# Rebalancing ScalarE, VectorE and TensorE work around the mixer's output projection and the end of the dense FFN

A Trainium2 kernel in raw Bass, reviewed for correctness before it was run.

## The reference

~~~python
import jax, jax.numpy as jnp
from jax import lax
import numpy as np
D_MODEL = 1024
BATCH = 1
SEQ = 256
DEPTH = 2
RET_HEADS = 4
RET_DK = 64
RET_DV = 128
FOX_HEADS = 4
FOX_DH = 64
MEM_HEADS = 4
MEM_DH = 64
MEM_LEN = 256
D_MIX = RET_HEADS * RET_DV + FOX_HEADS * FOX_DH + MEM_HEADS * MEM_DH
RET_CHUNK = 128
Q_BLOCK = 128
D_FF = 2752
N_EXPERTS = 8
TOP_K = 2
ROPE_BASE = 10000.0
EPS = 1e-6
N_DENSE = (DEPTH + 1) // 2
N_MOE = DEPTH // 2
IN_SPLIT = (RET_HEADS * RET_DK, RET_HEADS * RET_DK, RET_HEADS * RET_DV, RET_HEADS * RET_DV,
            FOX_HEADS * FOX_DH, FOX_HEADS * FOX_DH, FOX_HEADS * FOX_DH, FOX_HEADS,
            MEM_HEADS * MEM_DH)
IN_COLS = sum(IN_SPLIT)
kernel_name = "hybrid_retention_fox_memory_moe_trunk"
def rms_norm(x, g):
    xf = x.astype(jnp.float32)
    y = xf * lax.rsqrt(jnp.mean(xf * xf, axis=-1, keepdims=True) + EPS)
    return (y * g.astype(jnp.float32)).astype(x.dtype)
def rope(x, pos):
    half = x.shape[-1] // 2
    inv_freq = ROPE_BASE ** (-jnp.arange(half, dtype=jnp.float32) / half)
    ang = pos[:, None] * inv_freq[None, :]
    cos = jnp.cos(ang)[:, None, :]
    sin = jnp.sin(ang)[:, None, :]
    xf = x.astype(jnp.float32)
    x1, x2 = xf[..., :half], xf[..., half:]
    return jnp.concatenate([x1 * cos - x2 * sin, x2 * cos + x1 * sin], axis=-1).astype(x.dtype)
def retention(q, k, v):
    B, S, H, dk = q.shape
    dv = v.shape[-1]
    C = RET_CHUNK
    N = S // C
    log_g = jnp.log(1.0 - 2.0 ** (-5.0 - jnp.arange(H, dtype=jnp.float32)))
    def chunks(t):
        return t.astype(jnp.float32).reshape(B, N, C, H, t.shape[-1]).transpose(0, 3, 1, 2, 4)
    qc = chunks(q) * (dk ** -0.5)
    kc = chunks(k)
    vc = chunks(v)
    idx = jnp.arange(C, dtype=jnp.float32)
    diff = idx[:, None] - idx[None, :]
    dmat = jnp.where(diff >= 0, jnp.exp(log_g[:, None, None] * jnp.maximum(diff, 0.0)), 0.0)
    scores = jnp.einsum('bhnid,bhnjd->bhnij', qc, kc) * dmat[None, :, None]
    intra = jnp.einsum('bhnij,bhnje->bhnie', scores, vc)
    k_decay = jnp.exp(log_g[:, None] * (C - 1.0 - idx))
    kv = jnp.einsum('bhncd,bhnce->bhnde', kc * k_decay[None, :, None, :, None], vc)
    chunk_decay = jnp.exp(log_g * C)[None, :, None, None]
    def step(state, kv_n):
        return state * chunk_decay + kv_n, state
    _, prev = lax.scan(step, jnp.zeros((B, H, dk, dv), jnp.float32), jnp.moveaxis(kv, 2, 0))
    prev = jnp.moveaxis(prev, 0, 2)
    q_decay = jnp.exp(log_g[:, None] * (idx + 1.0))
    cross = jnp.einsum('bhncd,bhnde->bhnce', qc * q_decay[None, :, None, :, None], prev)
    out = intra + cross
    return out.transpose(0, 2, 3, 1, 4).reshape(B, S, H, dv)
def forgetting_attention(q, k, v, log_f):
    B, S, H, d = q.shape
    NB = S // Q_BLOCK
    scale = d ** -0.5
    c = lax.cumsum(log_f, axis=1).transpose(0, 2, 1)
    qh = q.transpose(0, 2, 1, 3)
    kh = k.transpose(0, 2, 1, 3)
    vh = v.transpose(0, 2, 1, 3)
    q_blocks = qh.reshape(B, H, NB, Q_BLOCK, d).transpose(2, 0, 1, 3, 4)
    c_blocks = c.reshape(B, H, NB, Q_BLOCK).transpose(2, 0, 1, 3)
    k_pos = jnp.arange(S)
    def block(args):
        qb, cb, i = args
        s = jnp.einsum('bhqd,bhkd->bhqk', qb, kh).astype(jnp.float32) * scale
        s = s + (cb[..., :, None] - c[:, :, None, :])
        q_pos = i * Q_BLOCK + jnp.arange(Q_BLOCK)
        s = jnp.where(k_pos[None, :] <= q_pos[:, None], s, -jnp.inf)
        p = jax.nn.softmax(s, axis=-1)
        return jnp.einsum('bhqk,bhkd->bhqd', p.astype(vh.dtype), vh)
    out = lax.map(block, (q_blocks, c_blocks, jnp.arange(NB)))
    return out.transpose(1, 0, 3, 2, 4).reshape(B, S, H, d)
def memory_attention(q, mk, mv):
    d = q.shape[-1]
    s = jnp.einsum('bshd,bmhd->bhsm', q, mk).astype(jnp.float32) * (d ** -0.5)
    p = jax.nn.softmax(s, axis=-1)
    return jnp.einsum('bhsm,bmhd->bshd', p.astype(mv.dtype), mv)
def hybrid_mixer(h, mem, w_in, forget_bias, fox_q_g, fox_k_g, mem_q_g, mem_k_g,
                 mem_norm_g, w_mem_kv, out_norm_g, w_out):
    B, S, _ = h.shape
    M = mem.shape[1]
    pos = jnp.arange(S, dtype=jnp.float32)
    proj = h @ w_in
    cuts = tuple(int(i) for i in np.cumsum(IN_SPLIT)[:-1])
    rq, rk, rv, rg, fq, fk, fv, ff, mq = jnp.split(proj, cuts, axis=-1)
    rq = rope(rq.reshape(B, S, RET_HEADS, RET_DK), pos)
    rk = rope(rk.reshape(B, S, RET_HEADS, RET_DK), pos)
    ret = retention(rq, rk, rv.reshape(B, S, RET_HEADS, RET_DV))
    fq = rms_norm(fq.reshape(B, S, FOX_HEADS, FOX_DH), fox_q_g)
    fk = rms_norm(fk.reshape(B, S, FOX_HEADS, FOX_DH), fox_k_g)
    log_f = jax.nn.log_sigmoid((ff + forget_bias).astype(jnp.float32))
    fox = forgetting_attention(fq, fk, fv.reshape(B, S, FOX_HEADS, FOX_DH), log_f)
    mkv = rms_norm(mem, mem_norm_g) @ w_mem_kv
    mk, mv = jnp.split(mkv, 2, axis=-1)
    mk = rms_norm(mk.reshape(B, M, MEM_HEADS, MEM_DH), mem_k_g)
    mv = mv.reshape(B, M, MEM_HEADS, MEM_DH)
    mq = rms_norm(mq.reshape(B, S, MEM_HEADS, MEM_DH), mem_q_g)
    memo = memory_attention(mq, mk, mv)
    g_ret, g_fox, g_mem = jnp.split(out_norm_g, (RET_HEADS * RET_DV, RET_HEADS * RET_DV + FOX_HEADS * FOX_DH))
    ret_o = rms_norm(ret.astype(h.dtype), g_ret.reshape(RET_HEADS, RET_DV)).reshape(B, S, -1) * jax.nn.silu(rg)
    fox_o = rms_norm(fox, g_fox.reshape(FOX_HEADS, FOX_DH)).reshape(B, S, -1)
    mem_o = rms_norm(memo, g_mem.reshape(MEM_HEADS, MEM_DH)).reshape(B, S, -1)
    y = jnp.concatenate([ret_o, fox_o.astype(ret_o.dtype), mem_o.astype(ret_o.dtype)], axis=-1)
    return (y @ w_out).astype(h.dtype)
def swiglu(h, w_gate, w_up, w_down):
    return (jax.nn.silu(h @ w_gate) * (h @ w_up)) @ w_down
def moe_ffn(h, router_w, wg, wu, wd):
    B, S, D = h.shape
    t = h.reshape(B * S, D)
    logits = (t @ router_w).astype(jnp.float32)
    top_vals, top_idx = lax.top_k(logits, TOP_K)
    gates = jax.nn.softmax(top_vals, axis=-1)
    combine = jnp.sum(jax.nn.one_hot(top_idx, N_EXPERTS, dtype=jnp.float32) * gates[..., None], axis=1)
    y = jnp.zeros((B * S, D), jnp.float32)
    for e in range(N_EXPERTS):
        y = y + combine[:, e:e + 1] * swiglu(t, wg[e], wu[e], wd[e]).astype(jnp.float32)
    return y.astype(h.dtype).reshape(B, S, D)
def setup_inputs(seed: int = 0) -> dict:
    key = jax.random.key(seed)
    ks = jax.random.split(key, 22)
    f32 = jnp.float32
    def w(k, shape, fan_in):
        return jax.random.normal(k, shape, f32) * (fan_in ** -0.5)
    def gain(k, shape):
        return 1.0 + 0.02 * jax.random.normal(k, shape, f32)
    return {
        "x": jax.random.normal(ks[0], (BATCH, SEQ, D_MODEL), f32),
        "mem": jax.random.normal(ks[1], (BATCH, MEM_LEN, D_MODEL), f32),
        "attn_norm_g": gain(ks[2], (DEPTH, D_MODEL)),
        "w_in": w(ks[3], (DEPTH, D_MODEL, IN_COLS), D_MODEL),
        "forget_bias": jax.random.uniform(ks[4], (DEPTH, FOX_HEADS), f32, minval=1.0, maxval=3.0),
        "fox_q_norm_g": gain(ks[5], (DEPTH, FOX_DH)),
        "fox_k_norm_g": gain(ks[6], (DEPTH, FOX_DH)),
        "mem_q_norm_g": gain(ks[7], (DEPTH, MEM_DH)),
        "mem_k_norm_g": gain(ks[8], (DEPTH, MEM_DH)),
        "mem_norm_g": gain(ks[9], (DEPTH, D_MODEL)),
        "w_mem_kv": w(ks[10], (DEPTH, D_MODEL, 2 * MEM_HEADS * MEM_DH), D_MODEL),
        "out_norm_g": gain(ks[11], (DEPTH, D_MIX)),
        "w_out": w(ks[12], (DEPTH, D_MIX, D_MODEL), D_MIX),
        "ffn_norm_g": gain(ks[13], (DEPTH, D_MODEL)),
        "dense_w_gate": w(ks[14], (N_DENSE, D_MODEL, D_FF), D_MODEL),
        "dense_w_up": w(ks[15], (N_DENSE, D_MODEL, D_FF), D_MODEL),
        "dense_w_down": w(ks[16], (N_DENSE, D_FF, D_MODEL), D_FF),
        "router_w": w(ks[17], (N_MOE, D_MODEL, N_EXPERTS), D_MODEL),
        "expert_w_gate": w(ks[18], (N_MOE, N_EXPERTS, D_MODEL, D_FF), D_MODEL),
        "expert_w_up": w(ks[19], (N_MOE, N_EXPERTS, D_MODEL, D_FF), D_MODEL),
        "expert_w_down": w(ks[20], (N_MOE, N_EXPERTS, D_FF, D_MODEL), D_FF),
    }
def reference(x, mem, attn_norm_g, w_in, forget_bias, fox_q_norm_g, fox_k_norm_g, mem_q_norm_g,
              mem_k_norm_g, mem_norm_g, w_mem_kv, out_norm_g, w_out, ffn_norm_g, dense_w_gate,
              dense_w_up, dense_w_down, router_w, expert_w_gate, expert_w_up, expert_w_down):
    for l in range(DEPTH):
        h = rms_norm(x, attn_norm_g[l])
        x = x + hybrid_mixer(h, mem, w_in[l], forget_bias[l], fox_q_norm_g[l], fox_k_norm_g[l],
                             mem_q_norm_g[l], mem_k_norm_g[l], mem_norm_g[l], w_mem_kv[l],
                             out_norm_g[l], w_out[l])
        h = rms_norm(x, ffn_norm_g[l])
        j = l // 2
        if l % 2 == 0:
            x = x + swiglu(h, dense_w_gate[j], dense_w_up[j], dense_w_down[j])
        else:
            x = x + moe_ffn(h, router_w[j], expert_w_gate[j], expert_w_up[j], expert_w_down[j])
    return x
_drawn_inputs = setup_inputs
def setup_inputs(seed=0):
    import zlib
    import numpy as np
    out = dict(_drawn_inputs(seed))
    spreads = {}
    factors = {'fox_k_norm_g': 4.857, 'mem_k_norm_g': 2.827}
    for name, (base, spread) in spreads.items():
        noise = np.random.default_rng([zlib.crc32(name.encode()), seed]).standard_normal(out[name].shape)
        drawn = base * np.exp(spread * noise) if base else spread * noise
        out[name] = __import__('jax').numpy.asarray(drawn.astype(out[name].dtype))
    for name, factor in factors.items():
        out[name] = (out[name] * factor).astype(out[name].dtype)
    return out
~~~

## The kernel before

This version passed the check below.

Parts that the change does not touch are left out, as marked.

~~~python
from contextlib import ExitStack
import numpy as np
import concourse.bass as bass
from concourse import mybir
F32 = mybir.dt.float32
F32R = mybir.dt.float32r
BF16 = mybir.dt.bfloat16
I32 = mybir.dt.int32
U32 = mybir.dt.uint32
ACT = mybir.ActivationFunctionType
ALU = mybir.AluOpType
AX = mybir.AxisListType
P = 128
SEQ, D = 256, 1024
NB = SEQ // P
KT = D // P
DEPTH = 2
RH, RDV = 4, 128
DH = 64
H = 4
QK = H * DH
EPS = 1e-6
SCALE = DH ** -0.5
D_FF = 2752
E_ = 8
W = 512
LAST = D_FF - (D_FF // W - 1) * W
CH = [W] * (D_FF // W - 1) + [-(-LAST // 256) * 128, LAST - -(-LAST // 256) * 128]
C0 = [sum(CH[:c]) for c in range(len(CH))]
assert all(256 < n <= W for n in CH)
NCH = len(CH)
RAW, SPLIT = 9, 3
SLOT = 2080
LPC = 6
assert (LPC * NCH) % RAW == 0 and RAW % SPLIT == 0
NEG = -1e30
RQ, RV, RG, FQ, FV, FF, MQ = 0, 512, 1024, 1536, 2048, 2304, 2308
G_ATT, G_FFN, G_OUT, G_MEM = 0, 16, 32, 48
G_FQ, G_FK, G_MQ, G_MK = 64, 66, 68, 70
BIAS, ROUT = 72, 80
NPAR = ROUT + KT * E_
T_ID = 0
T_DEC = T_ID + P
T_COS = T_DEC + 4 * SEQ
T_SIN = T_COS + NB * 32
T_TRI = T_SIN + NB * 32
T_ONE = T_TRI + P
T_MASK = T_ONE + P
T_IOTA = T_MASK + P
NTAB = T_IOTA + P
AR_AUG, AR_FV, AR_RQK, AR_RV = 0, 1056, 1568, 2592
AR_FT, AR_MQT, AR_PF, AR_PT = 3616, 5664, 6176, 8224
NAR = AR_PT + 1536
HEAD_AT = [0, 2, 1, 3]
# ... lines 55 to 69 left out
LOADS = loads_of_trunk()
MOE0 = len(LOADS)
MOE_LOADS = E_ * NCH * LPC
LAYER_LOADS = 14
# ... lines 74 to 76 left out
def build(nc, x, mem, w_in, w_mem_kv, w_out, dwg, dwu, dwd, ewg, ewu, ewd, par, tab, out):
    with ExitStack() as ctx:
        def sb(name, shape, dt=F32):
            return ctx.enter_context(nc.sbuf_tensor(name, shape, dt))
        sems = {}
        def sem(name):
            if name not in sems:
                sems[name] = ctx.enter_context(nc.semaphore("s_" + name))
# ... lines 85 to 117 left out
        ps = ctx.enter_context(nc.psum_tensor("ps", [P, 8, W], F32))
        with nc.sbuf_tensor("arena", [P, NAR], F32) as arena:
# ... lines 120 to 193 left out
        PAIR = 2 * NCH * LPC
# ... lines 195 to 201 left out
        def landed(eng, n, it=0):
            eng.wait_ge(sem(f"landed{n % RAW}"), counted(16 * (n // RAW + 1), it, PAIR // RAW * 16))
        def used(eng, n, it=0):
            eng.wait_ge(sem("weights_used"), counted(n + 1, it))
        def split_hi(eng, n, shape, it=0):
# ... lines 207 to 210 left out
            eng.activation(whi[0:rows, n % SPLIT, 0:k * cols], raw[0:rows, n % RAW, 0:k * cols],
                           ACT.Copy).then_inc(sem("hi_ready"), 1)
        def split_lo(eng, n, shape, it=0):
            eng.wait_ge(sem("hi_ready"), counted(n + 1, it))
# ... lines 215 to 243 left out
        FLUSH = [ffn_shape("down", NCH - 1, h) for h in range(2)]
        TURNS = {"mem0": 0, "mem1": 1, "att0": 2, "out0": 3, "ffn0": 4, "att1": 5, "out1": 6, "ffn1": 7}
        TURNED = {name: i for i, name in enumerate(n for n in TURNS if n != "mem1")}
        X_ADDED = {"ffn0": 0, "att1": NB, "ffn1": 2 * NB}
        SCALED = {"att0": 0, "ffn0": 1, "att1": 2, "ffn1": 3}
        UNITS = [(u % NB, u // NB) for u in range(2 * NB)]
# ... lines 250 to 255 left out
        GAIN = {"mem0": G_MEM, "mem1": G_MEM + KT, "att0": G_ATT, "att1": G_ATT + KT, "out0": G_OUT,
                "out1": G_OUT + KT, "ffn0": G_FFN, "ffn1": G_FFN + KT}
        SQ = {name: i for i, name in enumerate(
            ("fqk0", "mq0", "mk", "fo0", "ro0", "mo0", "fqk1", "mq1", "fo1", "ro1", "mo1"))}
        DENSE_UNITS = NB * NCH
# ... lines 261 to 304 left out
        def _(pe):
# ... lines 306 to 312 left out
            def stat(b, k):
                return sthi[:, b, k, :], stlo[:, b, k, :]
            def turn(name, units=range(4)):
                for u in units:
                    b, half = UNITS[u]
# ... lines 318 to 325 left out
                    elif half == 0:
                        pe.wait_ge(sem("ret_rows"), NB * int(name[-1]) + b + 1)
                    else:
                        pe.wait_ge(sem("mem_rows"), NB * int(name[-1]) + b + 1)
# ... lines 330 to 357 left out
            def mixer(l, n):
# ... lines 359 to 381 left out
                transposes(lambda i: ps[:, 2 + i // 4, (i % 4) * P:(i % 4 + 1) * P],
                           [rqk[:, b, c * P:(c + 1) * P] for c in range(4) for b in range(NB)])\
                    .then_inc(sem("r_turned"), 1)
                pe.wait_ge(sem("f_T"), 2 * v)
# ... lines 386 to 446 left out
                for b in range(NB):
                    for h in range(RH):
                        a = HEAD_AT[h]
                        dst = ps[:, b, h * RDV:(h + 1) * RDV]
                        last = pe.matmul(dst, rpT0[:, a, b * P:(b + 1) * P], rval[:, 0, h * RDV:(h + 1) * RDV],
                                         start=True, stop=(b == 0))
                        if b:
                            last = pe.matmul(dst, rpT1[:, a, :], rval[:, 1, h * RDV:(h + 1) * RDV], start=False, stop=True)
                last.then_inc(sem("r_valued"), 1)
                for b in range(NB):
                    pe.wait_ge(sem("m_exp"), NB * l + b + 1)
                    transposes(lambda i: ps[:, 2 + 2 * b + i // 4, (i % 4) * P:(i % 4 + 1) * P],
                               [pm[b][:, HEAD_AT[h], j * P:(j + 1) * P] for h in range(H) for j in range(NB)])\
                        .then_inc(sem("m_pturned"), 1)
                pe.wait_ge(sem("m_pT"), NB * v)
                for b in range(NB):
                    for h in range(H):
                        dst = ps[:, 6, b * QK + h * DH:b * QK + (h + 1) * DH]
                        for j in range(NB):
                            last = pe.matmul(dst, mpT[b][:, 2 * h + j, :], mval[:, l, j, h * DH:(h + 1) * DH],
                                             start=(j == 0), stop=(j == NB - 1))
                last.then_inc(sem("m_valued"), 1)
                for q in range(4):
                    m = n + 10 + q
                    if q % 2 == 0:
                        turn(f"out{l}", range(q, q + 2))
                    pe.wait_ge(sem("lo_ready"), m + 1)
                    for b in range(NB):
                        turned_in(f"out{l}", NB * (q // 2) + b)
                        for k in range(2):
                            for half in range(2):
                                last = product(ps[:, 2 * b + half, :], P, stat(b, 2 * q + k), m, k, 2, D,
                                               half * W, (half + 1) * W, start=(q == 0 and k == 0), stop=(q == 3 and k == 1))
                        if q == 3 and b == 0:
                            last.then_inc(sem("block_summed"), 1)
                    last.then_inc(sem("weights_used"), 1)
            def widths(kind, n, it, c, h, nb, par, bank, unit, fresh=None):
                pe.wait_ge(sem("lo_ready"), counted(n + 1, it))
                for b in range(nb):
                    if fresh:
                        turned_in(fresh, NB * h + b)
                    if h == 0 and unit + b >= nb:
                        pe.wait_ge(sem("silu_done" if kind == "gate" else "hidden_ready"),
                                   counted(unit + b - nb + 1, it, 2 * NCH))
                    for k in range(4):
                        last = product(ps[:, bank + b, 0:CH[c]], P, stat(b if nb > 1 else par, 4 * h + k), n, k, 4,
                                       CH[c], 0, CH[c], start=(h == 0 and k == 0), stop=(h == 1 and k == 3))
# ... lines 494 to 519 left out
            mixer(0, IN0)
            turn("ffn0")
            n = DENSE0
            for c in range(NCH):
# ... lines 524 to 542 left out
            for h in range(2):
                down(n + h, 0, NCH - 1, h, NB, NB * (NCH - 1), False, True)
            turn("att1")
            mixer(1, IN1)
            turn("ffn1")
            pe.wait_ge(sem("router_lo"), 1)
            for k in range(KT):
# ... lines 550 to 657 left out
        def _(act):
# ... lines 659 to 663 left out
            def step(n):
                ahead(split_hi, act, n)
            def turn(name, units=range(4)):
                hi, _ = stationary(name)
                for u in units:
                    b, half = UNITS[u]
                    act.wait_ge(sem("turn_scaled"), 4 * TURNS[name] + u + 1)
                    act.activation(hi[:, b, 4 * half:4 * half + 4, :].rearrange("p k t -> p (k t)"), scaled[:, u % 2, :],
                                   ACT.Copy).then_inc(sem("turn_hi"), 1)
            def by_row(dst, src, func, scales):
                for b in range(NB):
# ... lines 675 to 683 left out
            def memory_values(l):
                act.wait_ge(sem("mem_scale"), 1)
                used(act, KV0 + 2 * l + 1)
                by_row(mem_rows[l], ps[:, 2 * l:2 * l + 2, 0:QK], ACT.Copy, mem_scale)
                by_row(mval[:, l, :, :], ps[:, 2 * l:2 * l + 2, QK:2 * QK], ACT.Copy, mem_scale).then_inc(sem("kv_copied"), 1)
            def memory_squares():
                act.wait_ge(sem("kv_copied"), DEPTH)
                act.activation(scaled[:, :, 0:QK], mem_rows[0], ACT.Square)
                squares("mk", scaled[:, :, QK:2 * QK], mem_rows[1])
            turn("mem0")
            split_hi(act, 0, shape_of(0))
            split_hi(act, 1, shape_of(1))
            turn("mem1")
            split_hi(act, 2, shape_of(2))
            step(KV0)
            step(KV0 + 1)
            turn("att0")
            memory_values(0)
            step(KV0 + 2)
            step(KV0 + 3)
            memory_values(1)
            act.wait_ge(sem("params"), 16)
            act.activation(rthi[:, :, :].rearrange("p k e -> p (k e)"), prm[:, ROUT:ROUT + KT * E_], ACT.Copy)\
                .then_inc(sem("router_hi"), 1)
            def mixer(l, n):
# ... lines 709 to 711 left out
                act.wait_ge(sem("row_scale"), SCALED[f"att{l}"] + 1)
                squares(f"fqk{l}", sq_early[:, :, :], ps[:, 0:2, :], row_scale)
                step(n + 2)
                act.wait_ge(sem("z_ready"), v)
                then(act.activation(st[:, 88:96], st[:, 80:88], ACT.Exp, scale=-1.0))
                act.activation(st[:, 96:104], st[:, 88:96], ACT.Ln, bias=1.0).then_inc(sem("ln_done"), 1)
                step(n + 3)
                squares(f"mq{l}", sq_early[:, :, 0:QK], ps[:, 6:8, 0:QK], row_scale)
                if l == 0:
                    memory_squares()
# ... lines 722 to 725 left out
                act.activation(fT[0:66, H:2 * H, :].rearrange("p h t -> p (h t)"),
                               ps[0:66, 6:8, :].rearrange("p c t -> p (c t)"), ACT.Copy,
                               scale=prm[0:66, G_FK + l:G_FK + l + 1]).then_inc(sem("f_T"), 1)
                act.wait_ge(sem("r_turned"), v)
                act.activation(rT.rearrange("p c t -> p (c t)"), ps[:, 2:4, :].rearrange("p c t -> p (c t)"), ACT.Copy)\
                    .then_inc(sem("r_T"), 1)
                by_row(rval[:, :, :], ps[:, 0:2, :], ACT.Copy, row_scale).then_inc(sem("rv_copied"), 1)
                def exps(b, src, dst, at, maxed, done):
                    act.wait_ge(sem(maxed), NB * l + b + 1)
                    for a in range(H):
                        c = at + b * H + a
                        last = act.activation(dst[:, a, :], src(a), ACT.Exp, bias=st[:, c:c + 1],
                                              accum_out=st[:, c + 8:c + 9])
                    last.then_inc(sem(done), 1)
                exps(0, lambda a: ps[:, 4, a * P:(a + 1) * P], pf0, 32, "f_max", "f_exp")
                exps(1, lambda a: ps[:, 5 + a // 2, (a % 2) * SEQ:(a % 2 + 1) * SEQ], pf1, 32, "f_max", "f_exp")
                step(n + 7)
                step(n + 8)
                used(act, n + 9)
                by_row(yret, ps[:, 0:2, :], ACT.Silu, row_scale).then_inc(sem("gate_silu"), 1)
                act.wait_ge(sem("f_pturned"), NB * l + 1)
                act.activation(fpT0.rearrange("p h t -> p (h t)"), ps[:, 4, :], ACT.Copy).then_inc(sem("f_pT"), 1)
                exps(0, lambda a: ps[:, 2 + a // 2, (a % 2) * SEQ:(a % 2 + 1) * SEQ], pm[0], 48, "m_max", "m_exp")
                step(n + 9)
                act.wait_ge(sem("f_out"), v)
                squares(f"fo{l}", scaled[:, :, 0:QK], yfox)
                exps(1, lambda a: ps[:, 4 + a // 2, (a % 2) * SEQ:(a % 2 + 1) * SEQ], pm[1], 48, "m_max", "m_exp")
                act.wait_ge(sem("r_valued"), v)
                squares(f"ro{l}", scaled[:, :, :], ps[:, 0:2, :])
                act.wait_ge(sem("m_pturned"), NB * l + 1)
                act.activation(mpT[0].rearrange("p h t -> p (h t)"), ps[:, 2:4, :].rearrange("p c t -> p (c t)"), ACT.Copy)\
                    .then_inc(sem("m_pT"), 1)
                turn(f"out{l}", (0, 1))
                act.wait_ge(sem("m_out"), v)
                squares(f"mo{l}", scaled[:, :, 0:QK], ymem)
                turn(f"out{l}", (2, 3))
                for q in range(3):
                    step(n + 10 + q)
                next_turn(f"ffn{l}", n + 13)
            def next_turn(name, n):
                used(act, n)
                turn(name)
                for b in range(NB):
                    last = act.activation(tok[:, b, :], xres[:, b, :], ACT.Square, accum_out=sum_sq[:, b:b + 1])
                last.then_inc(sem("x_squared"), 1)
                step(n)
            def silus(it, c, nb, bank, unit):
                for b in range(nb):
                    if unit + b >= nb:
                        act.wait_ge(sem("hidden_ready"), counted(unit + b - nb + 1, it, 2 * NCH))
                    scale = row_scale[:, b:b + 1] if nb > 1 else 1.0
                    act.activation(sil[:, b, 0:CH[c]], ps[:, bank + b, 0:CH[c]], ACT.Silu, scale=scale)\
                        .then_inc(sem("silu_done"), 1)
            def hidden_hi(it, c, nb, bank, unit):
                for b in range(nb):
                    act.wait_ge(sem("hid_turned"), counted(unit + b + 1, it, 2 * NCH))
                    full, rest = CH[c] // P, CH[c] % P
                    last = act.activation(hidhi[:, b, 0:full, :].rearrange("p k t -> p (k t)"), ps[:, bank + b, 0:full * P],
                                          ACT.Copy)
                    if rest:
                        last = act.activation(hidhi[0:rest, b, full, :], ps[0:rest, bank + b, full * P:(full + 1) * P], ACT.Copy)
                    last.then_inc(sem("hid_hi"), 1)
            mixer(0, IN0)
            n = DENSE0
            act.wait_ge(sem("row_scale"), SCALED["ffn0"] + 1)
            for c in range(NCH):
                step(n)
                if c:
                    hidden_hi(0, c - 1, NB, 2, NB * (c - 1))
                used(act, n + 1)
                silus(0, c, NB, 0, NB * c)
                step(n + 1)
                for i in range(4 if 0 < c < NCH - 1 else 2):
                    step(n + 2 + i)
                n += LPC if 0 < c < NCH - 1 else 4
            step(n)
            step(n + 1)
            used(act, n + 1)
            n += 2
            hidden_hi(0, NCH - 1, NB, 2, NB * (NCH - 1))
            step(n)
            next_turn("att1", n + 1)
            mixer(1, IN1)
            act.wait_ge(sem("logits_summed"), 1)
            act.activation(hid[0:E_, 0, 0:SEQ], ps[0:E_, 0, 0:SEQ], ACT.Copy).then_inc(sem("logits_copied"), 1)
            act.wait_ge(sem("row_scale"), SCALED["ffn1"] + 1)
            by_row(tokhi[:, :, :], xres[:, :, :], ACT.Copy, row_scale).then_inc(sem("rows_hi"), 1)
            act.wait_ge(sem("top_two"), 1)
            act.activation(st[:, 108:110], st[:, 106:108], ACT.Exp).then_inc(sem("gate_exp"), 1)
            def onehot_out(k, it, par):
                act.wait_ge(sem("onehot_turned"), counted(k + 1, it, 2))
                act.activation(onehotT[:, par, :, :].rearrange("p b t -> p (b t)"), ps[:, 3, 0:NB * P], ACT.Copy)\
                    .then_inc(sem("onehot_T"), 1)
            def rows_copy(k, it, half):
                act.wait_ge(sem("collected"), counted(2 * k + half + 1, it, 4))
                if half == 0 and (k or not isinstance(it, int)):
                    act.wait_ge(sem("gathered"), counted(2 * k, it, 4))
                act.activation(tok[:, 0, half * W:(half + 1) * W], ps[:, 3, :], ACT.Copy).then_inc(sem("rows_copied"), 1)
            def gathered_hi(k, it, par, half):
                act.wait_ge(sem("gathered_scaled"), counted(2 * k + half + 1, it, 4))
                act.activation(sthi[:, par, 4 * half:4 * half + 4, :].rearrange("p k t -> p (k t)"), scaled[:, half, :],
                               ACT.Copy).then_inc(sem("gathered_hi"), 1)
            def out_copy(k, it):
                if k or not isinstance(it, int):
                    act.wait_ge(sem("scattered"), counted(2 * k, it, 4))
                act.activation(outhi[:, :], ps[:, 4:6, :].rearrange("p c n -> p (c n)"), ACT.Copy).then_inc(sem("out_hi"), 1)
            def expert_pair(rnd, it):
                def after(par, c, what, n):
# ... lines 834 to 836 left out
                    if what in (("gate", 1), ("down", 1)) and (what[0] == "gate" or c == 0):
                        used(act, n, it)
                    if what == ("gate", 1):
                        silus(it, c, 1, 0, u)
                        if c or before:
                            hidden_hi(it, (c - 1) % NCH, 1, 1, u - 1)
                    if c == 2 and what == ("up", 0):
                        onehot_out(k + 1, it, 1 - par)
# ... lines 845 to 851 left out
            def expert_round(rnd):
# ... lines 853 to 856 left out
                for h in range(2):
                    split_hi(act, n0 + h, FLUSH[h])
                hidden_hi(0, NCH - 1, 1, 1, DENSE_UNITS + (rnd + 1) * E_ * NCH - 1)
                used(act, n0 + 1)
                out_copy((rnd + 1) * E_ - 1, 0)
            onehot_out(0, 0, 0)
# ... lines 863 to 873 left out
        def _(dve):
# ... lines 875 to 879 left out
            def step(n):
                ahead(split_lo, dve, n)
            def flat(t):
                return t.rearrange("p k t -> p (k t)")
            def scale_unit(src, gain, half, dst, done):
                g = prm[:, gain + 4 * half:gain + 4 * half + 4].unsqueeze(2).to_broadcast([P, 4, P])
                dve.tensor_tensor(dst.rearrange("p (k t) -> p k t", k=4), src.rearrange("p (k t) -> p k t", k=4),
                                  g, ALU.mult).then_inc(sem(done), 1)
            def turn(name, units=range(4)):
                _, to = stationary(name)
                hi, _ = stationary(name)
                def lo(u):
                    b, half = UNITS[u]
                    dve.wait_ge(sem("turn_hi"), 4 * TURNS[name] + u + 1)
                    dve.tensor_tensor(flat(to[:, b, 4 * half:4 * half + 4, :]), scaled[:, u % 2, :],
                                      flat(hi[:, b, 4 * half:4 * half + 4, :]).bitcast(F32), ALU.subtract)\
                        .then_inc(sem("turn_lo"), 1)
                for u in units:
# ... lines 898 to 930 left out
            def head_scales(name, sq, width, hh, rows=None):
# ... lines 932 to 940 left out
                return r
            def by_head(dst, src, scales, width):
                hh = scales.shape[2]
                return dve.tensor_tensor(dst if len(dst.shape) == 4 else dst.rearrange("p b (h d) -> p b h d", d=width),
# ... lines 945 to 957 left out
            def memory_turned():
                dve.wait_ge(sem("mk_turned"), 1)
                for l in range(DEPTH):
                    last = dve.tensor_scalar(flat(mkT[:, l, :, :]), ps[:, 2 + l, :], prm[:, G_MK + l:G_MK + l + 1], None,
                                             ALU.mult)
                last.then_inc(sem("mk_T"), 1)
            def next_turn(name, n, banks, late=None):
                count = (n == DENSE0 - 1, n == IN1 - 1, n == MOE0 - 1).index(True)
                for b in range(NB):
                    if b:
                        used(dve, n)
                    else:
                        dve.wait_ge(sem("block_summed"), count + 1)
                    at = banks + 2 * b
                    dve.tensor_tensor(xres[:, b, :], xres[:, b, :], flat(ps[:, at:at + 2, :]), ALU.add)\
                        .then_inc(sem("x_added"), 1)
                turn(name)
                if late is not None:
                    step(late)
# ... lines 977 to 981 left out
            dve.wait_ge(sem("params"), 16)
            turn("mem0")
            split_lo(dve, 0, shape_of(0))
            split_lo(dve, 1, shape_of(1))
            turn("mem1")
            split_lo(dve, 2, shape_of(2))
            step(KV0)
# ... lines 989 to 991 left out
            step(KV0 + 1)
            turn("att0")
            dve.wait_ge(sem("x_in"), 16)
            row_scales(xres, row_scale, "row_scale", 1, "att0")
# ... lines 996 to 1000 left out
            dve.wait_ge(sem("router_hi"), 1)
            dve.tensor_tensor(flat(rtlo[:, :, :]), prm[:, ROUT:ROUT + KT * E_], flat(rthi[:, :, :]).bitcast(F32),
                              ALU.subtract).then_inc(sem("router_lo"), 1)
            def mixer(l, n):
# ... lines 1005 to 1008 left out
                step(n + 1)
                r = head_scales(f"fqk{l}", sq_early[:, :, :], DH, 2 * H, row_scale)
                then(dve.tensor_scalar(r[:, :, 0:H], r[:, :, 0:H], SCALE, None, ALU.mult))
                by_head(aug[:, :, :, 0:DH], ps[:, 0:2, :], r, DH).then_inc(sem("fqk_rows"), 1)
                z, az = (st[:, a:a + 8] for a in (72, 80))
                pair = lambda t: t.rearrange("p (b h) -> p b h", b=NB)
                used(dve, n + 2)
                for b in range(NB):
                    then(dve.scalar_tensor_tensor(out=z[:, b * H:(b + 1) * H], in0=ps[:, 2 + b, QK:QK + H],
# ... lines 1018 to 1025 left out
                step(n + 3)
                r = head_scales(f"mq{l}", sq_early[:, :, 0:QK], DH, H, row_scale)
                by_head(ymem, ps[:, 6:8, 0:QK], r, DH).then_inc(sem("mq_rows"), 1)
                step(n + 4)
                step(n + 5)
# ... lines 1031 to 1036 left out
                src = ps[:, 2:4, :].rearrange("p b (h c i) -> p b h c i", c=2, i=32)
                dst = rqk.rearrange("p b (h c i) -> p b h c i", c=2, i=32)
                cs, sn = (t.unsqueeze(2).to_broadcast([P, NB, 8, 32]) for t in (rot[:, 0], rot[:, 1]))
                for c, op in ((0, ALU.subtract), (1, ALU.add)):
                    tmp = sq_early[:, :, c * QK:(c + 1) * QK].rearrange("p b (h i) -> p b h i", i=32)
                    dve.tensor_tensor(dst[:, :, :, c, :], src[:, :, :, c, :], cs, ALU.mult)
                    then(dve.tensor_tensor(tmp, src[:, :, :, 1 - c, :], sn, ALU.mult))
# ... lines 1044 to 1046 left out
                dve.wait_ge(sem("f_turned"), v)
                dve.tensor_scalar(flat(fT[0:66, 0:H, :]), flat(ps[0:66, 4:6, :]), prm[0:66, G_FQ + l:G_FQ + l + 1], None,
                                  ALU.mult).then_inc(sem("f_T"), 1)
                def maxima(b, src, at, scored, done):
                    dve.wait_ge(sem(scored), NB * l + b + 1)
                    c = at + b * H
                    dve.tensor_reduce(st[:, c:c + H], src, AX.X, ALU.max, negate=True).then_inc(sem(done), 1)
                maxima(0, ps[:, 4, :].rearrange("p (h k) -> p h k", h=H), 32, "f_scored", "f_max")
                maxima(1, ps[:, 5:7, :].rearrange("p c (h k) -> p (c h) k", h=2), 32, "f_scored", "f_max")
                dve.wait_ge(sem("mq_turned"), v)
                dve.tensor_scalar(flat(mqT), ps[:, 7, :], prm[:, G_MQ + l:G_MQ + l + 1], SCALE, ALU.mult, ALU.mult)\
                    .then_inc(sem("mq_T"), 1)
                step(n + 7)
                if l == 0:
                    memory_keys()
                step(n + 8)
                if l == 0:
                    memory_turned()
                dve.wait_ge(sem("f_pturned"), NB * l + 2)
                dve.tensor_copy(flat(fpT1), flat(ps[:, 5:7, :])).then_inc(sem("f_pT"), 1)
                maxima(0, ps[:, 2:4, :].rearrange("p c (h k) -> p (c h) k", h=2), 48, "m_scored", "m_max")
                def weigh(dst, bank, at):
                    s, r = (st[:, a:a + 8].rearrange("p (b h) -> p b h", b=NB) for a in (at + 8, 112))
                    then(dve.reciprocal(r, s))
                    return by_head(dst, ps[:, bank, :].rearrange("p (b d) -> p b d", b=NB), r, DH)
                step(n + 9)
                dve.wait_ge(sem("f_valued"), v)
                weigh(yfox, 7, 32 + 0).then_inc(sem("f_out"), 1)
                maxima(1, ps[:, 4:6, :].rearrange("p c (h k) -> p (c h) k", h=2), 48, "m_scored", "m_max")
                dve.wait_ge(sem("r_scored"), 2 * l + 1)
                dve.tensor_tensor(flat(rpT0), flat(ps[:, 0:2, :]), flat(decay), ALU.mult).then_inc(sem("r_decayed"), 1)
                dve.wait_ge(sem("r_scored"), 2 * l + 2)
                dve.tensor_tensor(rpT1.rearrange("p (c h) i -> p c h i", c=2),
                                  ps[:, 6:8, 0:2 * P].rearrange("p c (h i) -> p c h i", h=2),
                                  decay[:, :, 0:P].rearrange("p (c h) i -> p c h i", c=2), ALU.mult).then_inc(sem("r_decayed"), 1)
                r = head_scales(f"fo{l}", scaled[:, :, 0:QK], DH, H)
                by_head(yfox, yfox, r, DH)
                dve.wait_ge(sem("m_pturned"), NB * l + 2)
                dve.tensor_copy(flat(mpT[1]), flat(ps[:, 4:6, :])).then_inc(sem("m_pT"), 1)
                r = head_scales(f"ro{l}", scaled[:, :, :], RDV, RH)
                then(by_head(sq_early[:, :, :], ps[:, 0:2, :], r, RDV))
                for b in range(NB):
                    dve.tensor_tensor(yret[:, b], yret[:, b], sq_early[:, b, :], ALU.mult).then_inc(sem("ret_rows"), 1)
                turn(f"out{l}", (0, 1))
                dve.wait_ge(sem("m_valued"), v)
                ins = weigh_mem(ps[:, 6, :])
                ins.then_inc(sem("m_out"), 1)
                r = head_scales(f"mo{l}", scaled[:, :, 0:QK], DH, H)
                for b in range(NB):
                    dve.tensor_tensor(ymem[:, b, :].rearrange("p (h d) -> p h d", d=DH),
                                      ymem[:, b, :].rearrange("p (h d) -> p h d", d=DH),
                                      r[:, b, :].unsqueeze(2).to_broadcast([P, H, DH]), ALU.mult)\
                        .then_inc(sem("mem_rows"), 1)
                turn(f"out{l}", (2, 3))
                for q in range(3):
                    step(n + 10 + q)
                next_turn(f"ffn{l}", n + 13, 0)
            def weigh_mem(src):
                s = st[:, 56:64].rearrange("p (b c h) -> p b h c", b=NB, c=2)
                r = st[:, 112:120].rearrange("p (b h c) -> p b h c", b=NB, c=2)
                then(dve.reciprocal(r, s))
                return by_head(ymem, src.rearrange("p (b d) -> p b d", b=NB),
                               st[:, 112:120].rearrange("p (b h) -> p b h", b=NB), DH)
            def hidden(it, c, nb, bank, unit):
                for b in range(nb):
# ... lines 1112 to 1120 left out
                    hidden.then_inc(sem("hidden_ready"), 1)
            def hidden_lo(it, c, nb, bank, unit):
                for b in range(nb):
                    dve.wait_ge(sem("hid_hi"), counted(unit + b + 1, it, 2 * NCH))
                    full, rest = CH[c] // P, CH[c] % P
                    last = dve.tensor_tensor(flat(hidlo[:, b, 0:full, :]), ps[:, bank + b, 0:full * P],
                                             flat(hidhi[:, b, 0:full, :]).bitcast(F32), ALU.subtract)
                    if rest:
                        last = dve.tensor_tensor(hidlo[0:rest, b, full, :], ps[0:rest, bank + b, full * P:(full + 1) * P],
                                                 hidhi[0:rest, b, full, :].bitcast(F32), ALU.subtract)
                    last.then_inc(sem("hid_lo"), 1)
            mixer(0, IN0)
            n = DENSE0
            for c in range(NCH):
                step(n)
                if c:
                    hidden_lo(0, c - 1, NB, 2, NB * (c - 1))
                step(n + 1)
                rest = 4 if 0 < c < NCH - 1 else 2
                n += 2 + rest
                for i in range(rest):
                    if i == rest - 1:
                        used(dve, n - 1)
                        hidden(0, c, NB, 2, NB * c)
                    step(n - rest + i)
            step(n)
            step(n + 1)
            n += 2
            hidden_lo(0, NCH - 1, NB, 2, NB * (NCH - 1))
            next_turn("att1", n + 1, 4, n)
            mixer(1, IN1)
            dve.wait_ge(sem("logits"), 1)
            lg = st[:, 0:NB * E_].rearrange("p (b e) -> p b e", b=NB)
            then(by_row(lg, ps[:, 1, 0:NB * E_].rearrange("p (b e) -> p b e", b=NB), row_scale))
            for b in range(NB):
                last = dve.max(mx[:, b, :], lg[:, b, :])
            then(last)
            for b in range(NB):
                last = dve.max_index(mi[:, b, :], mx[:, b, :], lg[:, b, :])
            then(last)
            then(dve.tensor_copy(mif[:, :, :], mi[:, :, :]))
            dve.tensor_tensor(st[:, 106:108].unsqueeze(2), mx[:, :, 1:2], mx[:, :, 0:1], ALU.subtract)\
                .then_inc(sem("top_two"), 1)
            iota = tb[:, T_IOTA:T_IOTA + P]
            for b in range(NB):
                last = dve.tensor_scalar(sel[:, b, :], iota[:, 0:E_], mif[:, b, 0:1], None, ALU.is_equal)
            then(last)
            for b in range(NB):
                last = dve.scalar_tensor_tensor(out=sel[:, b, :], in0=iota[:, 0:E_], scalar=mif[:, b, 1:2],
                                                in1=sel[:, b, :], op0=ALU.is_equal, op1=ALU.add)
# ... lines 1171 to 1210 left out
            def gathered_rest(k, it, par, half):
                dve.wait_ge(sem("gathered_hi"), counted(2 * k + half + 1, it, 4))
                dve.tensor_tensor(flat(stlo[:, par, 4 * half:4 * half + 4, :]), scaled[:, half, :],
                                  flat(sthi[:, par, 4 * half:4 * half + 4, :]).bitcast(F32), ALU.subtract)\
                    .then_inc(sem("gathered_lo"), 1)
            def out_rest(k, it):
                dve.wait_ge(sem("out_hi"), counted(k + 1, it, 2))
                dve.tensor_tensor(outlo[:, :], flat(ps[:, 4:6, :]), outhi[:, :].bitcast(F32), ALU.subtract).then_inc(sem("out_copied"), 1)
            def scatter_add(k, e, it, b):
                dve.wait_ge(sem("scattered"), counted(2 * k + b + 1, it, 4))
                gate = comb[:, b, e:e + 1] if isinstance(it, int) else comb[:, b, bass.ds(it * 2 + e, 1)]
                if k or b or not isinstance(it, int):
                    dve.wait_ge(sem("scatter_added"), counted(2 * k + b, it, 4))
                dve.scalar_tensor_tensor(out=xres[:, b, :], in0=flat(ps[:, 6:8, :]), scalar=gate, in1=xres[:, b, :],
                                         op0=ALU.mult, op1=ALU.add).then_inc(sem("scatter_added"), 1)
            def expert_pair(rnd, it):
                def after(par, c, what, n):
# ... lines 1228 to 1230 left out
                    if what in (("gate", 1), ("up", 1)):
                        used(dve, n, it)
                    if what == ("gate", 1) and (c or before):
                        hidden_lo(it, (c - 1) % NCH, 1, 1, u - 1)
                    if what == ("up", 1):
                        hidden(it, c, 1, 2, u)
# ... lines 1237 to 1247 left out
            def expert_round(rnd):
# ... lines 1249 to 1252 left out
                for h in range(2):
                    split_lo(dve, n0 + h, FLUSH[h])
                hidden_lo(0, NCH - 1, 1, 1, DENSE_UNITS + (rnd + 1) * E_ * NCH - 1)
                k = (rnd + 1) * E_ - 1
                out_rest(k, 0)
# ... lines 1258 to 1308 left out
_INS = ["x", "mem", "w_in", "w_mem_kv", "w_out", "dense_w_gate", "dense_w_up", "dense_w_down",
        "expert_w_gate", "expert_w_up", "expert_w_down"]
def kernel(**inputs):
# ... lines 1312 to 1318 left out
    args = [nc.dram_tensor(n, a.shape, F32, kind="ExternalInput").ap() for n, a in arrays.items()]
    args.append(nc.dram_tensor("out_x", (1, SEQ, D), F32, kind="ExternalOutput").ap())
# ... lines 1321 to 1324 left out
~~~

## The change

The change shortens the serial stretch at the end of each mixer. ScalarE now copies both transposed memory-probability blocks out of PSUM, so VectorE goes straight to the retention norm and gate, with `rqk` as scratch and one weight split (`step(n + 9)`) moved later. TensorE transposes the fox and memory half of the mixed rows after the first output-weight load instead of the second, so its scaling and hi/lo split overlap the projection. At the end of the dense FFN, the last hidden chunk is split ahead of the next weight split, so the flush down-projection can start sooner.

~~~diff
--- before.py
+++ after.py
@@ -467,10 +467,10 @@
                                              start=(j == 0), stop=(j == NB - 1))
                 last.then_inc(sem("m_valued"), 1)
                 for q in range(4):
                     m = n + 10 + q
-                    if q % 2 == 0:
-                        turn(f"out{l}", range(q, q + 2))
+                    if q < 2:
+                        turn(f"out{l}", (2 * q, 2 * q + 1))
                     pe.wait_ge(sem("lo_ready"), m + 1)
                     for b in range(NB):
                         turned_in(f"out{l}", NB * (q // 2) + b)
                         for k in range(2):
@@ -751,11 +751,13 @@
                 squares(f"fo{l}", scaled[:, :, 0:QK], yfox)
                 exps(1, lambda a: ps[:, 4 + a // 2, (a % 2) * SEQ:(a % 2 + 1) * SEQ], pm[1], 48, "m_max", "m_exp")
                 act.wait_ge(sem("r_valued"), v)
                 squares(f"ro{l}", scaled[:, :, :], ps[:, 0:2, :])
-                act.wait_ge(sem("m_pturned"), NB * l + 1)
-                act.activation(mpT[0].rearrange("p h t -> p (h t)"), ps[:, 2:4, :].rearrange("p c t -> p (c t)"), ACT.Copy)\
-                    .then_inc(sem("m_pT"), 1)
+                for b in range(NB):
+                    act.wait_ge(sem("m_pturned"), NB * l + b + 1)
+                    act.activation(mpT[b].rearrange("p h t -> p (h t)"),
+                                   ps[:, 2 + 2 * b:4 + 2 * b, :].rearrange("p c t -> p (c t)"), ACT.Copy)\
+                        .then_inc(sem("m_pT"), 1)
                 turn(f"out{l}", (0, 1))
                 act.wait_ge(sem("m_out"), v)
                 squares(f"mo{l}", scaled[:, :, 0:QK], ymem)
                 turn(f"out{l}", (2, 3))
@@ -798,12 +800,12 @@
                 for i in range(4 if 0 < c < NCH - 1 else 2):
                     step(n + 2 + i)
                 n += LPC if 0 < c < NCH - 1 else 4
             step(n)
+            used(act, n + 1)
+            hidden_hi(0, NCH - 1, NB, 2, NB * (NCH - 1))
             step(n + 1)
-            used(act, n + 1)
             n += 2
-            hidden_hi(0, NCH - 1, NB, 2, NB * (NCH - 1))
             step(n)
             next_turn("att1", n + 1)
             mixer(1, IN1)
             act.wait_ge(sem("logits_summed"), 1)
@@ -1068,9 +1070,8 @@
                 def weigh(dst, bank, at):
                     s, r = (st[:, a:a + 8].rearrange("p (b h) -> p b h", b=NB) for a in (at + 8, 112))
                     then(dve.reciprocal(r, s))
                     return by_head(dst, ps[:, bank, :].rearrange("p (b d) -> p b d", b=NB), r, DH)
-                step(n + 9)
                 dve.wait_ge(sem("f_valued"), v)
                 weigh(yfox, 7, 32 + 0).then_inc(sem("f_out"), 1)
                 maxima(1, ps[:, 4:6, :].rearrange("p c (h k) -> p (c h) k", h=2), 48, "m_scored", "m_max")
                 dve.wait_ge(sem("r_scored"), 2 * l + 1)
@@ -1080,14 +1081,13 @@
                                   ps[:, 6:8, 0:2 * P].rearrange("p c (h i) -> p c h i", h=2),
                                   decay[:, :, 0:P].rearrange("p (c h) i -> p c h i", c=2), ALU.mult).then_inc(sem("r_decayed"), 1)
                 r = head_scales(f"fo{l}", scaled[:, :, 0:QK], DH, H)
                 by_head(yfox, yfox, r, DH)
-                dve.wait_ge(sem("m_pturned"), NB * l + 2)
-                dve.tensor_copy(flat(mpT[1]), flat(ps[:, 4:6, :])).then_inc(sem("m_pT"), 1)
+                step(n + 9)
                 r = head_scales(f"ro{l}", scaled[:, :, :], RDV, RH)
-                then(by_head(sq_early[:, :, :], ps[:, 0:2, :], r, RDV))
-                for b in range(NB):
-                    dve.tensor_tensor(yret[:, b], yret[:, b], sq_early[:, b, :], ALU.mult).then_inc(sem("ret_rows"), 1)
+                then(by_head(rqk, ps[:, 0:2, :], r, RDV))
+                for b in range(NB):
+                    dve.tensor_tensor(yret[:, b], yret[:, b], rqk[:, b, :], ALU.mult).then_inc(sem("ret_rows"), 1)
                 turn(f"out{l}", (0, 1))
                 dve.wait_ge(sem("m_valued"), v)
                 ins = weigh_mem(ps[:, 6, :])
                 ins.then_inc(sem("m_out"), 1)
@@ -1143,11 +1143,11 @@
                         used(dve, n - 1)
                         hidden(0, c, NB, 2, NB * c)
                     step(n - rest + i)
             step(n)
+            hidden_lo(0, NCH - 1, NB, 2, NB * (NCH - 1))
             step(n + 1)
             n += 2
-            hidden_lo(0, NCH - 1, NB, 2, NB * (NCH - 1))
             next_turn("att1", n + 1, 4, n)
             mixer(1, IN1)
             dve.wait_ge(sem("logits"), 1)
             lg = st[:, 0:NB * E_].rearrange("p (b e) -> p b e", b=NB)
~~~

## The check

The check is the build for the chip, then a run in the instruction-level simulator with its race detector on. The run must end, and the outputs must be finite and agree with the reference within bounds. The ways it can end:

A. it passes
B. a data race: two accesses to the same memory (SBUF, PSUM or DRAM) that nothing orders, a PSUM bank conflict among them
C. a semaphore race: a wait that different increments can meet, or an increment or clear that is not ordered with a wait and can change what the wait sees
D. deadlock or hang: instructions wait on each other for ever, whether the build finds the cycle, the simulator stops, or the run times out
E. NaN or inf turns up in an output or on the way
F. wrong values: finite, but they differ from the reference by more than the check allows
G. a read of memory that was never written or still holds another tile's data, or an access out of bounds
H. the build refuses the kernel: no space, an operand or instruction that the hardware rules do not allow, or a check of the builder such as low-precision accumulation
I. the chip stops the program with an error

## The review, before the run

**Scratch moved from `sq_early` to `rqk`.** This comes first because VectorE also loses its wait on `m_pturned`.
- `rqk` is written by the rope step and read by the PE transposes that increment `r_turned`. VectorE has since passed `r_scored` at `2 * l + 2`, which PE raises after those transposes.
- `head_scales("ro")` also needs ScalarE's squares, which follow `r_valued`. If `rT` or `rpT` shares these bytes, PE has finished with them by then.
- The remaining danger is `pm` or `mpT` lying over `AR_RQK` (1568 to 2592), because PE may still be reading those. The views are not shown. The sizes suggest otherwise: `pm` and `mpT` need 2048 words each, which is exactly the PF or FT region, and `rpT0` plus `rpT1` need 1536, the size of PT.
- Shape is fine: `rqk` is `[P, NB, 512]`, as `sq_early` was. `then(by_head(rqk, ...))` orders the read that follows.

**`mpT[1]` on ScalarE.**
- PE raises `m_pturned` once per block, and ScalarE waits for `NB*l+1` and then `NB*l+2`. `m_pT` now gets two increments from one engine, and PE waits for `NB * v`, which is 2 and then 4.
- PE needs `m_exp` 2 before the second transpose. ScalarE's `exps(1, ...)` stands earlier in its program, so no cycle forms.
- Banks: ScalarE reads 2,3 while PE fills 4,5. It reads 4,5 while PE is held on `m_pT` and VectorE reads 0,1. The Trainium skill's PSUM page forbids two engines in the same bank and quadrant at once; that does not occur here.

**`scaled`.** `r_valued` never ordered the `ro` squares behind VectorE's read of the `fo` squares, so the guard must be inside `squares`/`head_scales`. It is untouched, and `head_scales("fo")` still precedes the moved step.

**`step(n + 9)` on VectorE.**
- Steps remain in the order n+8, n+9, n+10, so `lo_ready` counts are unchanged. The initial three splits, with `SPLIT` = 3, indicate that step m splits load m+3, so this one yields n+12, first used at q = 2.
- It needs `hi_ready` from ScalarE's own `step(n+9)`, which precedes ScalarE's wait on `f_out`. PE used load n+9 before `f_valued`, because ScalarE waits `used(act, n + 9)` before it copies `fpT0`.
- The VectorE work that now runs ahead of it has explicit waits: `f_valued`, `m_scored`, `r_scored`.

**Earlier `turn(out, (2, 3))` on PE.**
- With q = 0 and 1, `(2*q, 2*q+1)` still gives units 0,1 and then 2,3.
- Units 2,3 need `mem_rows`. VectorE reaches that after `turn(out, (0, 1))`, `m_valued`, `m_out` and the `mo` squares. None of these needs q = 1, and `step(n+10)` comes later on both engines.
- The open sums are in banks 0 to 3. The same transposes already ran with those sums open between q = 1 and q = 2, so their bank is separate. Bank 6 has been read before `mem_rows`.
- Loads q = 0 and 1 use half 0, and `turned_in` indices are unchanged.

**Dense tail.**
- NCH is 6. After the loop, n and n+1 are the down loads of chunk 4, and n+2 and n+3 are the flush.
- `hidhi` and `hidlo` hold one chunk each. ScalarE keeps `used(act, n + 1)` before `hidden_hi`, so chunk 4 has been consumed.
- VectorE's `hidden_lo` no longer follows `step(n+1)`. It still waits on `hid_hi`, which ScalarE raises only after that `used` wait, so the order holds transitively.
- Splits for n+2 and n+3 are issued by step(n-1) and step(n), before `hidden_hi`. The flush cannot starve, and the delayed split is n+4, for the next layer.

**Numerics and initialisation.** The same products accumulate in the same order. `mpT[1]` gets the `ACT.Copy` that `mpT[0]` already had. Every scratch byte is written before it is read.

Least trust: `rqk` as scratch without the `m_pturned` wait, since the arena's overlays are out of sight.

A 0.88, B 0.06, C 0.01, D 0.02, E 0.003, F 0.017, G 0.004, H 0.004, I 0.002

Forecast: A.

## The result

The version passed the check.

## An earlier try

An earlier version of this change failed with a data race:

~~~text
RaceCondition: Single-core race (core 0)
WRITE(arena) without proper synchronization with prior op READ(arena) which is PE instruction #524, but this WRITE is only synchronized with PE instructions through #523.
Prior Instruction I-2057 :  PE Matmult wait:S[s_m_exp]>=1 out=[dt.float32@ps_set+1024:[[4096, 128], [1, 128]]] in=[dt.float32@tb_set:[[1792, 128], [1, 128]], dt.float32@arena_set+6176:[[9760, 128], [1, 128]]] start_tensor_calc=True stop_tensor_calc=True is_transpose=True tile_size=(128, 128) tile_position=(0, 0) 
Current Instruction I-11229 : DVE TensorTensor wait:S[s_dve_step]>=102 out=[dt.float32@arena_set+6176:[[9760, 128], [1, 1024]]] in=[dt.float32@ps_set:[[4096, 128], [1, 1024]], dt.float32@st_set+16:[[128, 128], [1, 8], [0, 128]]] op=AluOpType.mult  update:S[s_dve_step]++1
~~~

From that version to this one:

~~~diff
--- before.py
+++ after.py
@@ -1078,21 +1078,21 @@
                 dve.tensor_tensor(flat(rpT0), flat(ps[:, 0:2, :]), flat(decay), ALU.mult).then_inc(sem("r_decayed"), 1)
                 dve.wait_ge(sem("r_scored"), 2 * l + 2)
                 dve.tensor_tensor(rpT1.rearrange("p (c h) i -> p c h i", c=2),
                                   ps[:, 6:8, 0:2 * P].rearrange("p c (h i) -> p c h i", h=2),
                                   decay[:, :, 0:P].rearrange("p (c h) i -> p c h i", c=2), ALU.mult).then_inc(sem("r_decayed"), 1)
                 r = head_scales(f"fo{l}", scaled[:, :, 0:QK], DH, H)
                 by_head(yfox, yfox, r, DH)
                 step(n + 9)
                 r = head_scales(f"ro{l}", scaled[:, :, :], RDV, RH)
-                then(by_head(sq_early[:, :, :], ps[:, 0:2, :], r, RDV))
-                for b in range(NB):
-                    dve.tensor_tensor(yret[:, b], yret[:, b], sq_early[:, b, :], ALU.mult).then_inc(sem("ret_rows"), 1)
+                then(by_head(rqk, ps[:, 0:2, :], r, RDV))
+                for b in range(NB):
+                    dve.tensor_tensor(yret[:, b], yret[:, b], rqk[:, b, :], ALU.mult).then_inc(sem("ret_rows"), 1)
                 turn(f"out{l}", (0, 1))
                 dve.wait_ge(sem("m_valued"), v)
                 ins = weigh_mem(ps[:, 6, :])
                 ins.then_inc(sem("m_out"), 1)
                 r = head_scales(f"mo{l}", scaled[:, :, 0:QK], DH, H)
                 for b in range(NB):
                     dve.tensor_tensor(ymem[:, b, :].rearrange("p (h d) -> p h d", d=DH),
                                       ymem[:, b, :].rearrange("p (h d) -> p h d", d=DH),
                                       r[:, b, :].unsqueeze(2).to_broadcast([P, H, DH]), ALU.mult)\
~~~

## Which parts matter

Each of these was run through the same check:

- the change without its part at lines 471 to 472 (from `if q % 2 == 0:`) of the kernel before: passed the check
- the change without its part at lines 755 to 757 (from `act.wait_ge(sem("m_pturned"), NB * l + 1)`) of the kernel before: deadlocked ("DeadlockException: Deadlock detected! / simulate(): machine quiescent with 42 timeline(s) still parked — deadlock: /   core 0 I-102: parked on SemWait { wait: SyncWait { sync_type: semaphore, id: 115, ant_name: Some("s_lo_ready"), wait_mode: sem_ge_imm, wait_value: Some(18), wait_reg: None }, receive_overhead_ns: 0 }")
- the change without its part at lines 1084 to 1089 (from `dve.wait_ge(sem("m_pturned"), NB * l + 2)`) of the kernel before: failed with a data race ("PsumBankConflict: PSUM bank conflict (core 0): Activation READ(ps) and the earlier DVE READ(ps) both use PSUM bank 4, partitions 0-31, and nothing orders them: the earlier instruction is DVE instruction #175 and engine Activation is only synchronized with DVE instructions through #160. Two engines may not access one 2048-byte PSUM bank within the same 32-partition quadrant at the same time, reads included and whether or not their bytes overlap (here partitions 0-127 on DVE and 0-127 on Activation): the bank is one single-ported RAM per partition and the ")

## Why

**The scratch of the retention norm.** The earlier try decides this place. VectorE had dropped `dve.wait_ge(sem("m_pturned"), NB * l + 2)` but still wrote the normed retention rows to `sq_early`.

The race report gives that write as 1024 words of the arena from 6176, and `AR_PF` is 6176. The PE read on the other side starts at 6176 too. It waits for `m_exp` >= 1 and writes `ps` at word 1024, which is bank 2. In `mixer`, that is the first transpose of `pm[0]` with l = 0 and b = 0, since `NB * l + b + 1` is then 1.

So `sq_early` lies over the memory probabilities of block 0. The removed wait had also kept VectorE from overwriting them before PE had transposed them. The report says VectorE was ordered behind PE only through #523, while the read is #524. That fits the order left over: PE raises `r_valued`, ScalarE waits for it before `squares(f"ro{l}"`, and VectorE's `head_scales` uses those squares. The `m_pturned` transposes come just after `r_valued` in PE's code.

The present version writes `then(by_head(rqk, ps[:, 0:2, :], r, RDV))`. By its name and size `rqk` fills words 1568 to 2592 of the arena, away from PF. The PE reads of it that are printed are the transposes that raise `r_turned`, and these come before `r_valued` in PE's code. So the order that was too weak for `sq_early` is enough for `rqk`. Going back to `sq_early` is the small slip, and it was run.

**One copier for `mpT[1]`.** PE waits for `NB * v` on `m_pT`, which calls for two increments per layer. The ScalarE loop gives both, after `m_pturned` reaches `NB * l + 1` and then `NB * l + 2`. The two halves of this move must go together.
- Without the ScalarE part, `mpT[1]` has no copier and `m_pT` gets one increment of two. PE's wait stands before its `m_valued` increment. VectorE's wait on `m_valued` stands before its `m_out` increment, and ScalarE's wait on `m_out` stands before its later steps. The run deadlocked. The one printed timeline, parked on `s_lo_ready` at 18, names no engine and looks like a waiter further down the chain.
- Without the VectorE part, both engines copy `mpT[1]` from banks 4 and 5. The run reported two unordered reads of bank 4, by Activation and DVE. This fits the two copies; DVE #175 was not counted out. That run also lost `step(n + 9)`, because the part that adds it back was left out; the report came from the bank.

**Earlier transposes of units 2 and 3.** This part is optional: without it the version also passes. With q = 0 and 1, `(2 * q, 2 * q + 1)` names the same four units. PE's turn at q = 1 waits for `mem_rows`. On VectorE this comes before `step(n + 10 + q)`, so it needs nothing that PE does at q = 1. If `mem_rows` came after a step that needs the load of q = 1 to have been used, the two would wait on each other (not run).

**Moved step and dense tail.** `step(n + 9)` still follows n + 8 and precedes n + 10, so the order of `lo_ready` increments stays. ScalarE keeps `used(act, n + 1)` ahead of `hidden_hi`, so `hidhi` is not rewritten before that load has been used. VectorE's `hidden_lo` waits on `hid_hi`, which ScalarE raises after that wait. Putting `hidden_hi` ahead of `used` could put the previous chunk at risk, unless PE's order in the lines left out already protects it (not run).

**Not settled.** The view declarations, `ahead` and `squares` are in lines left out. No run isolates the dense tail or the removal of the old `step(n + 9)`. How `scaled` is guarded between the `fo` and `ro` squares is not visible.

## On a chip

The pass shows neither the time saved nor the chip's own accuracy: the Trainium skill's page "ScalarE: Activation LUTs" measures table error for `exp` on trn2, and nothing shown says whether the simulator reproduces it. The order of accesses rests on the race detector's pass; no run on a chip is shown.

## The review in hindsight

The forecast was right. The step that decided it was to ask who could still be reading the new scratch once VectorE had lost its `m_pturned` wait, and to name `pm` as the remaining danger. The review's "Least trust" line points at the place where the earlier try did race.

That point was argued from region sizes ("The sizes suggest otherwise"), and the earlier race report bears it out for `pm[0]`, which starts at 6176, that is at `AR_PF`.

There is one real gap. The review never asked why the scratch had left `sq_early`, although the same hunk removes the wait. That question would have suggested that the two edits belong together, although the place of `sq_early` in the arena is not printed. The review also treated the ScalarE loop and the removed VectorE copy as safe without saying that either alone fails; the runs show a deadlock one way and a bank conflict the other.

## What to carry to other kernels

When a wait is removed because its engine no longer does the work it was for, list every later read and write on that engine that the wait also held back, and check which bytes those accesses share with other views of the same arena. When a copy moves from one engine to another, check both ends: if nobody does it, a semaphore count that a wait relies on can fall short and the kernel can deadlock, and if both do it, two engines may read one PSUM bank with nothing to order them. The Trainium skill's PSUM page counts two reads as a collision as well.
